# A change to a kernel

A Trainium2 kernel in raw Bass. Each change is traced through the code before it is run; then its result is given, and at the end why.

## The inputs

From the reference program:

~~~python
D_MODEL = 1024
BATCH = 1
SEQ = 512
DEPTH = 1
DEC_BATCH = 8
DEC_SEQ = 1
PAST_LEN = 4096
PAGE_SIZE = 128
HEAD_DIM = 64
N_HEADS_TOTAL = D_MODEL // HEAD_DIM
N_ATT_HEADS = N_HEADS_TOTAL // 2
N_RWKV_HEADS = N_HEADS_TOTAL - N_ATT_HEADS
ATT_WIDTH = N_ATT_HEADS * HEAD_DIM
RWKV_WIDTH = N_RWKV_HEADS * HEAD_DIM
DIL_PATTERNS = ((128, 1), (512, 4), (2048, 16))
MAX_WIN = max(w for w, _ in DIL_PATTERNS)
Q_BLOCK = 128
DECAY_LORA = max(32, int(round(1.8 * D_MODEL ** 0.5 / 32.0)) * 32)
AAA_LORA = max(32, int(round(1.8 * D_MODEL ** 0.5 / 32.0)) * 32)
GATE_LORA = max(32, int(round(0.6 * D_MODEL ** 0.8 / 32.0)) * 32)
D_FF = 256 * int(round(8 * D_MODEL / 3 / 256))
CONV_W = 3
LN_EPS = 1e-5
GN_EPS = 64e-5
ALPHA = (2.0 * DEPTH) ** 0.25
BETA = (8.0 * DEPTH) ** -0.25
RW_SPLITS = (RWKV_WIDTH, 2 * RWKV_WIDTH, 3 * RWKV_WIDTH, 3 * RWKV_WIDTH + DECAY_LORA, 3 * RWKV_WIDTH + DECAY_LORA + AAA_LORA)
IN_COLS = 3 * ATT_WIDTH + RW_COLS
~~~

The reference program's inputs, by name, type and shape:

~~~text
x_prompt: float32 [1, 512, 1024]
x_sample: float32 [8, 1, 1024]
cache_k_win: float32 [1, 8, 2048, 8, 64]
cache_v_win: float32 [1, 8, 2048, 8, 64]
state_shift: float32 [1, 8, 1024]
state_wkv: float32 [1, 8, 8, 64, 64]
state_conv: float32 [1, 8, 2, 2816]
w_in: float32 [1, 1024, 3360]
mu_shift: float32 [1, 1824]
w0: float32 [1, 512]
w_lora_up: float32 [1, 64, 512]
a0: float32 [1, 512]
a_lora_up: float32 [1, 64, 512]
g_lora_up: float32 [1, 160, 512]
k_k: float32 [1, 512]
k_a: float32 [1, 512]
r_k: float32 [1, 8, 64]
gn_w: float32 [1, 512]
gn_b: float32 [1, 512]
w_out: float32 [1, 1024, 1024]
ln1_g: float32 [1, 1024]
ln1_b: float32 [1, 1024]
w_ffn_in: float32 [1, 1024, 5632]
conv_w: float32 [1, 3, 2816]
conv_b: float32 [1, 2816]
w_ffn_out: float32 [1, 2816, 1024]
ln2_g: float32 [1, 1024]
ln2_b: float32 [1, 1024]
~~~

## The kernel

This version passes the check below. Parts that the changes do not touch are left out, as marked.

~~~python
import math
from contextlib import ExitStack
import numpy as np
import concourse.bass as bass
from concourse import mybir
F32 = mybir.dt.float32
F32R = mybir.dt.float32r
ALU = mybir.AluOpType
ACT = mybir.ActivationFunctionType
AX = mybir.AxisListType.X
P = 128
D = 1024
T = 512
B = 8
HD = 64
H = 8
AW = H * HD
KT = D // P
# ... lines 19 to 22 left out
TB = T // P
CC = AW // P
XC = T + 2 * B
XH = XC // 2
TC = T + B
TH = TC // 2
ALPHA = 2.0 ** 0.25
# ... lines 30 to 33 left out
N_ATT = 3 * CC
RW_TILES = [24, 25, 26] + list(range(N_ATT, N_ATT + 3 * CC))
J_RS, J_KS, J_VS = 3, 3 + CC, 3 + 2 * CC
SLOTS = [("r", 0), ("r", J_KS), ("r", J_KS + 1), ("r", J_KS + 2), ("r", J_KS + 3), ("a", 0), ("a", 4), ("a", 8),
# ... lines 38 to 42 left out
IN_ORDER = [i if kind == "a" else RW_TILES[i] for kind, i in SLOTS]
N_IN = len(IN_ORDER)
J_WA, J_G = 0, 1
J_V, J_K, J_KK, J_R = (3 + i * CC for i in range(4))
N_RW = N_IN - N_ATT
# ... lines 48 to 60 left out
NPAR = N_RW + 7 * CC + 4 * KT + 4 * FT + 2 + 4
NSB = 3
NKV = 3
# ... lines 64 to 66 left out
S_TICK = 10
# ... lines 68 to 75 left out
C_KK = C_A0 + CC
C_KA = C_KK + CC
# ... lines 78 to 111 left out
    before, upto = k[:, None] < t[None, :], k[:, None] <= t[None, :]
# ... lines 113 to 133 left out
def layer(nc, a):
    perm = ExitStack()
    def sem(name):
        return perm.enter_context(nc.semaphore(name))
# ... lines 138 to 141 left out
    banks = perm.enter_context(nc.psum_tensor("banks", [P, 8, 512], F32))
# ... lines 143 to 146 left out
    par = sb(perm, "par", [P, NPAR])
# ... lines 148 to 151 left out
    mixa_hi = sb(perm, "mixa_hi", [P, CC, TC], F32R)
    mixa_lo = sb(perm, "mixa_lo", [P, CC, TC], F32R)
# ... lines 154 to 172 left out
    rw = sb(mixer, "rw", [P, N_RW + CC, XC])
# ... lines 174 to 176 left out
    aa = sb(mixer, "aa", [P, CC, XC])
# ... lines 178 to 182 left out
    gath = sb(mixer, "gath", [P, CC, 6, B])
    onemka = sb(mixer, "onemka", [P, CC])
    pa = ExitStack()
    x_hi = sb(pa, "x_hi", [P, KT, XC], F32R)
    x_lo = sb(pa, "x_lo", [P, KT, XC], F32R)
# ... lines 188 to 192 left out
    pre = sb(pa, "pre", [P, 2, XC + 4])
# ... lines 194 to 201 left out
    att = sb(pa, "att", [P, N_ATT, XC])
# ... lines 203 to 219 left out
    sprob = sb(pb2, "sprob", [P, NSB, B * H])
# ... lines 221 to 229 left out
    atok = sb(pb2, "atok", [P, AW])
    ktok = sb(pb2, "ktok", [P, AW])
# ... lines 232 to 275 left out
    x_landed = [sem(f"x_landed{k}") for k in range(KT)]
# ... lines 277 to 286 left out
    const_landed = sem("const_landed")
# ... lines 288 to 291 left out
    x_hi_ready = sem("x_hi_ready")
    x_lo_ready = sem("x_lo_ready")
    in_copied = sem("in_copied")
    rw_ready = sem("rw_ready")
    pre_zero = sem("pre_zero")
# ... lines 297 to 306 left out
    a_mix_hi = sem("a_mix_hi")
# ... lines 308 to 320 left out
    s_pback = sem("s_pback")
    s_prob = sem("s_prob")
    s_pv = sem("s_pv")
    s_sum = sem("s_sum")
    s_mix_hi = sem("s_mix_hi")
# ... lines 326 to 329 left out
    lo_act = sem("lo_act")
# ... lines 331 to 342 left out
    ga_done = sem("ga_done")
# ... lines 344 to 351 left out
    y_rows_ps = sem("y_rows_ps")
# ... lines 353 to 355 left out
    bt_ps = sem("bt_ps")
    bt_done = sem("bt_done")
# ... lines 358 to 382 left out
    o_ps = sem("o_ps")
    z_ready = sem("z_ready")
# ... lines 385 to 389 left out
    gn_o = sem("gn_o")
# ... lines 391 to 396 stand in the diff
    n_root = sem("n_root")
# ... lines 398 to 416 left out
    N_CONST = 9
# ... lines 418 to 420 left out
        def own(signal):
            count[signal.name] = count.get(signal.name, 0) + 1
            engine.wait_ge(signal, count[signal.name])
# ... lines 424 to 431 left out
    def unit_of(x, u):
        return x[:, :, u * P:(u + 1) * P] if u < TB else x[:, :, T + 1:XC:2]
    def mixed(x, u):
# ... lines 435 to 440 stand in the diff
        return 2 + p if n == 0 else (2, 6)[p]
    @block.sync
    def _(sp):
        def weights(s):
            n = KT if s < N_IN else k_tiles(s - N_IN)
            if s >= 2:
                sp.wait_ge(w_hi_ready, s - 1)
                if s - 2 < N_IN:
                    sp.wait_ge(w_lo_ready, s - 1)
                else:
                    sp.wait_ge(w_late_ready, s - 1 - N_IN)
            sp.dma_start(w_raw[:, s % 2, 0:n * P], a["w"][s, :, 0:n * P]).then_inc(w_landed[s % 2], 16)
        def bias(h):
            if h >= 2:
                sp.wait_ge(a_biased, H * (h // 2))
            sp.dma_start(abias[:, h % 2, :], a["abias"][h]).then_inc(b_landed[h % 2], 16)
        def keys_of(b):
            r = b % NKV
            sp.wait_ge(kv_zero, min(b, NKV - 1) + 1)
            if b >= NKV:
                sp.wait_ge(s_red, b - NKV + 1)
            rows = a["ck"][b].rearrange("r h d -> r (h d)")
            o = r * NSB * AW
            sp.dma_start(kv[:, o:o + AW], rows[PAST - P:PAST, :]).then_inc(kv_landed[r], 16)
            sp.dma_start(kv[0:96, o + AW:o + 2 * AW], rows[PAST - 512:PAST - 128:4, :]).then_inc(kv_landed[r], 16)
            sp.dma_start(kv[0:96, o + 2 * AW:o + 3 * AW], rows[0:PAST - 512:16, :]).then_inc(kv_landed[r], 16)
        def new_key(b):
            r = b % NKV
            o = r * NSB * AW
            sp.dma_start(kv[96:97, o + AW:o + 2 * AW], srow[b:b + 1, AW:2 * AW]).then_inc(kv_landed[r], 16)
        def query(b):
            if b >= 2:
                sp.wait_ge(s_prod, b - 1)
            sp.dma_start(qs[:, b % 2, :], a["q_rows"][b:b + 1, :].broadcast_to([P, AW])).then_inc(q_landed[b % 2], 16)
        def values_of(v):
            g, t = divmod(v, NSB)
            if v == 0:
                sp.wait_ge(s_red, B)
            if v >= 2:
                sp.wait_ge(s_pv, v - 1)
            for j in range(4):
                b = 4 * g + j
                rows = a["cv"][b].rearrange("r h d -> r (h d)")
                o = (v % 2) * 4 * AW + j * AW
                if t == 0:
                    sp.dma_start(kv[:, o:o + AW], rows[PAST - P:PAST, :]).then_inc(vs_landed[v % 2], 16)
                elif t == 1:
                    sp.dma_start(kv[0:96, o:o + AW], rows[PAST - 512:PAST - 128:4, :]).then_inc(vs_landed[v % 2], 16)
                    sp.dma_start(kv[96:97, o:o + AW], srow[b:b + 1, 2 * AW:3 * AW]).then_inc(vs_landed[v % 2], 16)
# ... lines 490 to 495 stand in the diff
            sp.dma_start(t[:], a[n]).then_inc(const_landed, 16)
# ... lines 497 to 499 left out
        for s in range(2, N_IN):
# ... lines 501 to 507 left out
            if s == 25:
                sp.wait_ge(in_copied, 2 * v_slots[-1] + 2)
                sp.dma_start(a["att_out"], att[:, CC:3 * CC, :]).then_inc(att_left, 16)
        sp.wait_ge(n_spread, CC)
        sp.dma_start(low_up[:], a["own_head"]).then_inc(own_landed, 16)
        sp.wait_ge(w_hi_ready, N_IN)
        sp.wait_ge(w_lo_ready, N_IN)
        for v in range(2):
            sp.dma_start(swk[64 * v:64 * v + 64], a["swkv"][:, 32 * v:32 * v + 32, :]).then_inc(wkv_landed, 16)
        sp.wait_ge(slot_used, N_IN)
        sp.wait_ge(rw_ready, N_RW)
        sp.wait_ge(qb_done, 4 * CC)
        sp.wait_ge(a_mix_hi, CC)
# ... lines 521 to 523 left out
        keys_of(0)
# ... lines 525 to 528 left out
        query(0)
        new_key(0)
        query(1)
# ... lines 532 to 537 stand in the diff
                if q == 3:
                    continue
                sp.dma_start(svec[64 * v:64 * v + 64, q, :],
                             sixr[q * B:q * B + B, :].rearrange("b (h k) -> b h k", k=HD)).then_inc(sv_landed, 16)
# ... lines 542 to 562 stand in the diff
                         ssa[64 * v:64 * v + 64, 1, :]).then_inc(y_landed, 16)
# ... lines 564 to 572 stand in the diff
        sp.dma_start(a["wkv_out"], st[:, NCH, :]).then_inc(outs, 16)
        for l in range(6, L_FF):
            weights(N_IN + l)
        sp.wait_ge(gn_lo, NGN)
        sp.dma_start(cstate[:, :, :], a["cstate"]).then_inc(c_landed, 16)
        for l in range(L_FF, N_LATE):
            weights(N_IN + l)
        sp.wait_ge(tail_done, FT)
        sp.dma_start(a["conv_out"], tail[:, :, :]).then_inc(outs, 16)
        for half in range(2):
            for c in range(0, KT, 2):
                sp.wait_ge(ln_z, 2 * KT + KT * half + c + 2)
                sp.dma_start(a["y_out"][:, c:c + 2, span(half)], z[:, c:c + 2, span(half)]).then_inc(outs, 16)
        sp.wait_ge(outs, 16 * (3 + KT))
    @block.gpsimd
    def _(pool):
        own = settled(pool)
# ... lines 590 to 596 left out
        pool.memset(pre[:, :, 0:1], 0.0).then_inc(pre_zero, 1)
        own(pre_zero)
        pool.wait_ge(slot_used, N_IN)
        for r in range(NKV):
            pool.memset(kv[96:P, r * NSB * AW:(r + 1) * NSB * AW], 0.0).then_inc(kv_zero, 1)
            own(kv_zero)
        def products(b):
            r = b % NKV
            pool.wait_ge(kv_landed[r], 64 * (b // NKV + 1))
            pool.wait_ge(q_landed[b % 2], 16 * (b // 2 + 1))
            rows = kv[:, r * NSB * AW:(r + 1) * NSB * AW].rearrange("p (t n) -> p t n", t=NSB)
# ... lines 608 to 615 stand in the diff
            return x.unsqueeze(2).broadcast_to([P, 32, HD])
# ... lines 617 to 626 stand in the diff
        step(swt[:, :, :], vals(sval[:, :]), keys(2), ALU.mult)
        step(swk, swk, swt[:, :, :], ALU.add)
        step(swt[:, :, :], swk, keys(0), ALU.mult)
        def gate_parts(u):
# ... lines 631 to 636 left out
            pool.tensor_tensor(unit(gw_gate[:, u % 2, 0, :], u), unit(gsb, u),
                               par[:, C_GW:C_GW + CC].unsqueeze(2).broadcast_to([P, CC, w]), ALU.mult).then_inc(gn_g, 1)
# ... lines 639 to 642 left out
        def odd_low(half, i):
# ... lines 644 to 646 left out
            pool.tensor_tensor(x1_lo[:, x, span(half)], z[:, x, span(half)], x1_hi[:, x, span(half)].bitcast(F32),
                               ALU.subtract).then_inc(ln_lo_odd, 1)
# ... lines 649 to 668 left out
    def _(ac):
        own = settled(ac)
        def w_high(s):
# ... lines 672 to 674 left out
            ac.activation(w_hi[:, s % 2, :], w_raw[:, s % 2, :], ACT.Copy).then_inc(w_hi_ready, 1)
            own(w_hi_ready)
        def late_high(l):
            n, s = k_tiles(l), N_IN + l
            ac.wait_ge(w_landed[s % 2], 16 * (s // 2 + 1))
            if l < 2:
                ac.wait_ge(sw_y, 1)
            elif l < L_FF:
                ac.wait_ge(o_ps, min(4 * (l - 1), 2 * KT))
            elif l < L_FF + RING:
                ac.wait_ge(o_ps, Z_B + 2 * (l - L_FF + 1))
            elif l < L_DOWN + RING:
                ac.wait_ge(late_used, l - RING - L_FF + 1)
            else:
# ... lines 689 to 701 stand in the diff
                ac.wait_ge(half_used, s + 1)
            else:
                ac.wait_ge(slot_used, s + 1)
            lo = half * XH
            if kind == "a":
                if half == 0:
                    ac.wait_ge(x_lo_ready, KT)
                out = att[:, i, lo:lo + XH]
            else:
# ... lines 711 to 713 left out
                if r == 0:
                    ac.wait_ge(pre_zero, 1)
                out = pre[:, r % 2, 1 + lo:1 + lo + XH]
            ac.activation(out, banks[:, (2 * s + half) % 3, 0:XH], ACT.Copy).then_inc(in_copied, 1)
# ... lines 718 to 797 left out
        def rows_copy(i):
            ac.wait_ge(s_rows_ps, i + 1)
            ac.activation(srow[0:B, i * AW:(i + 1) * AW], banks[0:B, 7, :], ACT.Copy).then_inc(s_rows, 1)
            own(s_rows)
# ... lines 802 to 805 left out
        def x0_copy(n):
            for g in range(2):
                ac.wait_ge(x0_ps, 2 * n + g + 1)
                ac.activation(xx[:, 4 * g:4 * g + 4, 0, :],
                              banks[:, 4 * g, 0:256].rearrange("p (h s) -> p h s", h=4), ACT.Copy).then_inc(x0_done, 1)
                own(x0_done)
# ... lines 812 to 816 left out
        def wu_copy(n):
            for g, b in enumerate((3, 6)):
                ac.wait_ge(wu_ps, 2 * n + g + 1)
                ac.activation(nwu[:, 4 * g:4 * g + 4, :], banks[:, b, :].rearrange("p (h v) -> p h v", h=4),
                              ACT.Copy, scale=-1.0).then_inc(wu_done, 1)
                own(wu_done)
        def ny_copy(n):
            ac.wait_ge(ny_ps, n + 1)
            for j, b in enumerate((6, 2)):
                for c in range(CC):
                    x = slice(c * HD, (c + 1) * HD)
                    ins = ac.activation(nv[:, j, x], banks[:, b, x], ACT.Copy, scale=dec[:, c, 2 * n + j:2 * n + j + 1])
                ins.then_inc(nv_done, 1)
                own(nv_done)
            for j, b in enumerate((6, 2)):
                q = 2 * n + j
                ac.activation(yy[:, :, q * CH:(q + 1) * CH],
                              banks[:, b, 256:512].rearrange("p (c t) -> p c t", c=CC), ACT.Copy)\
                    .then_inc(y0_done, 1)
                own(y0_done)
# ... lines 837 to 844 stand in the diff
                own(bt_done)
        ac.wait_ge(ga_done, 1)
        ac.activation(gath[:, :, 1, :], gath[:, :, 1, :], ACT.Exp, scale=-DEC).then_inc(ga_exp, 1)
        own(ga_exp)
        ac.wait_ge(ends_in, 2 * CC)
        ac.activation(dec[:, :, :], dec[:, :, :], ACT.Exp, scale=DEC).then_inc(ends_done, 1)
# ... lines 851 to 860 stand in the diff
        for tb in range(1, TB):
            vt_copy(tb)
        for c in range(CC):
            ac.wait_ge(bo_done, c + 1)
            ac.activation(rw[:, J_V + c, :], rw[:, J_V + c, :], ACT.Identity, bias=col(C_GB + c)).then_inc(vb_done, 1)
            own(vb_done)
# ... lines 867 to 886 stand in the diff
        def gate_copy(u):
            ac.wait_ge(gate_ps, u + 1)
            if u >= 1:
                ac.wait_ge(gn_g, 2 * u)
            w = CC * (P if u < TB else B)
            ac.activation(gsb[:, 0:w], banks[:, 5, 0:w], ACT.Copy).then_inc(gn_gs, 1)
            own(gn_gs)
# ... lines 894 to 907 left out
        def gn_high(u):
# ... lines 909 to 918 stand in the diff
        own(s_mix_hi)
        ac.wait_ge(y_rows_ps, 1)
# ... lines 921 to 927 stand in the diff
        gn_root(0)
        gn_high(0)
        gate_copy(1)
        gn_square(1)
        late_high(3)
# ... lines 933 to 970 left out
        for half in range(2):
# ... lines 972 to 1016 left out
        def l2_shift(half, c):
            ac.wait_ge(ln_n, 2 * KT + KT * half + c + 1)
            ac.activation(z[:, c, span(half)], z[:, c, span(half)], ACT.Identity, bias=col(C_L2B + c)).then_inc(ln_z, 1)
# ... lines 1020 to 1033 left out
    def _(ve):
        own = settled(ve)
        chain = [0]
        def link(ins):
            chain[0] += 1
            ins.then_inc(dve, 1)
            ve.wait_ge(dve, chain[0])
        def tt(out, a0, a1, op):
            return ve.tensor_tensor(out, a0, a1, op)
        def stt(out, a0, s, a1, op0, op1):
            return ve.scalar_tensor_tensor(out, a0, s, a1, op0, op1)
        def w_low(s):
            ve.wait_ge(w_hi_ready, s + 1)
# ... lines 1047 to 1058 stand in the diff
        def shift(s):
            j = SLOTS[s][1]
            r = RW_SEQ.index(j)
            ve.wait_ge(in_copied, 2 * s + 2)
            cur, prev = pre[:, r % 2, 1:1 + XC], pre[:, r % 2, 0:XC]
            out = rw[:, place(j), :]
            link(tt(out, prev, cur, ALU.subtract))
            stt(out, out, col(C_MU + j), cur, ALU.mult, ALU.add).then_inc(rw_ready, 1)
            own(rw_ready)
        def soft(u):
# ... lines 1069 to 1075 left out
            stt(x, banks[:, 6 + u % 2, 0:n], HD ** -0.5, abias[:, h % 2, T - n:T], ALU.mult, ALU.add).then_inc(a_biased, 1)
# ... lines 1077 to 1085 left out
        def mix_lo(c):
            ve.wait_ge(a_mix_hi, c + 1)
            tt(mixa_lo[:, c, 0:T], banks[:, 5, :], mixa_hi[:, c, 0:T].bitcast(F32), ALU.subtract).then_inc(a_mix_lo, 1)
            own(a_mix_lo)
# ... lines 1090 to 1092 left out
        def decay_sums(c):
# ... lines 1094 to 1099 left out
            tt(x, x, refs[:, c, :].unsqueeze(2).broadcast_to([P, NCH, CH + 1]), ALU.subtract).then_inc(ends_in, 1)
# ... lines 1101 to 1104 left out
        def key_norm(c):
# ... lines 1106 to 1109 left out
            tt(kk2, kk2, banks[:, b:b + 2, 0:XH], ALU.mult).then_inc(kk_ap, 1)
# ... lines 1111 to 1113 left out
            link(tt(aa[:, c, :], kk, aa[:, c, :], ALU.mult))
        def transform(c):
            link(stt(yy[:, c, :], rw[:, J_R + c, :], col(C_RK + c), rw[:, J_K + c, :], ALU.mult, ALU.mult))
            ve.wait_ge(edec_done, 2 * c + 2)
            for x, e in ((rw[:, J_KK + c, 0:T], edec[:, 0, :, 0:CH]), (rw[:, J_R + c, 0:T], edec[:, 0, :, 1:CH + 1]),
                         (aa[:, c, 0:T], edec[:, 1, :, 1:CH + 1]), (rw[:, J_K + c, 0:T], edec[:, 1, :, 1:CH + 1])):
                x = x.rearrange("p (n t) -> p n t", t=CH)
# ... lines 1121 to 1131 stand in the diff
            if 3 <= s < 3 + CC:
                decay_sums(s - 3)
            if s == 7:
# ... lines 1135 to 1139 left out
                tt(kbig[:, :].rearrange("p (g t) -> p g t", g=4), knorm[:, :].unsqueeze(1).broadcast_to([P, 4, SUM]),
                   par[:, C_QUAD:C_QUAD + 4].unsqueeze(2).broadcast_to([P, 4, SUM]), ALU.mult).then_inc(n_inv, 1)
                own(n_inv)
                ve.wait_ge(lora_out, 2 * CC)
                ve.tensor_copy(gath[:, :, 1, :], yy[:, :, T + 1:XC:2]).then_inc(ga_done, 1)
# ... lines 1145 to 1148 left out
            k = s - S_TICK
            if 0 <= k < TICKS:
                for p in range(2):
                    soft(2 * k + p)
                for p in range(2):
# ... lines 1154 to 1163 stand in the diff
            hs = slice(4 * g, 4 * g + 4)
            link(tt(lower[:, hs, :, :].rearrange("p (c b) a s -> p b c (a s)", b=2),
                    banks[:, 4 * g:4 * g + 2, 0:256].rearrange("p b (c s) -> p b c s", c=2),
                    causal[:, 2 * CH:4 * CH].unsqueeze(1).unsqueeze(1).broadcast_to([P, 2, 2, 2 * CH]), ALU.mult))
            tt(xx[:, hs, 1, :], eye.unsqueeze(1).broadcast_to([P, 4, CH]), lower[:, hs, 1, :], ALU.subtract)\
# ... lines 1169 to 1236 left out
        def s_score(b):
            r = b % NKV
            ve.wait_ge(s_prod, b + 1)
            ve.tensor_reduce(sscore[:, :, b * H:(b + 1) * H],
                             kv[:, r * NSB * AW:(r + 1) * NSB * AW].rearrange("p (t h d) -> p t h d", t=NSB, d=HD),
                             AX, ALU.add).then_inc(s_red, 1)
            own(s_red)
# ... lines 1244 to 1249 left out
        def s_scaled():
            ve.wait_ge(s_exp, 1)
            link(ve.reciprocal(sstat[:, 2:3], sstat[:, 1:2]))
            ve.tensor_scalar(ssoft, ssoft, sstat[:, 2:3], None, ALU.mult).then_inc(s_prn, 1)
            own(s_prn)
        def own_heads(g):
            ve.wait_ge(own_landed, 16)
            ve.wait_ge(s_pv, NSB * (g + 1))
            tt(sown[:, g, :], banks[:, 7, :], low_up[:, :], ALU.mult).then_inc(s_own, 1)
            own(s_own)
        def state_sum(i):
            if i == 0:
                ve.wait_ge(sw_a, 1)
            else:
                ve.wait_ge(sw_a, 7)
# ... lines 1265 to 1275 stand in the diff
                if n == 0 and l == 1:
                    value_mask(0, 0)
                    value_mask(0, 1)
                if n >= 1 and l == 1:
# ... lines 1280 to 1299 stand in the diff
                for g in range(2):
# ... lines 1301 to 1305 left out
                if l == 3 and n >= 1:
# ... lines 1307 to 1317 stand in the diff
            ve.wait_ge(o_ps, (Z_A, Z_B)[half] + m + 1)
            tt(z[:, m, span(half)], z[:, m, span(half)], banks[:, 2 * (m % 2), 0:TH], ALU.add).then_inc(z_ready, 1)
            own(z_ready)
        def gn_gted(u):
            ve.wait_ge(n_sq, SQ_G + u + 1)
            ve.wait_ge(gn_g, 2 * u + 1)
            tt(unit(gyc, u), unit(banks[:, 4, :], u), unit(gw_gate[:, u % 2, 0, :], u), ALU.mult).then_inc(gn_ya, 1)
# ... lines 1325 to 1332 left out
        def gn_out(u):
            ve.wait_ge(n_spread, SP_G + u + 1)
            link(tt(unit(gyc, u), unit(gyc, u), unit(banks[:, 4, :], u), ALU.mult))
            ve.wait_ge(gn_g, 2 * u + 2)
            tt(unit(gyc, u), unit(gyc, u), unit(gw_gate[:, u % 2, 1, :], u), ALU.add).then_inc(gn_o, 1)
            own(gn_o)
        def gn_low(u):
# ... lines 1340 to 1385 stand in the diff
        gn_gted(4)
# ... lines 1387 to 1402 left out
        def ln_centre(half, i):
            ve.wait_ge(ln_mb, half + 1)
            x = z[:, 2 * i:2 * i + 2, span(half)]
            tt(x, x, across(1), ALU.subtract).then_inc(ln_c, 1)
# ... lines 1407 to 1544 left out
    def _(pe):
        def mm(out, l, r, start=True, stop=True):
            return pe.matmul(out, l, r, start=start, stop=stop)
        def in_product(s, beside):
            pe.wait_ge(w_lo_ready, s + 1)
            for half in range(2):
                g = 2 * s + half
                if g >= 3:
                    pe.wait_ge(in_copied, g - 2)
# ... lines 1554 to 1561 stand in the diff
                    if i < KT - 1:
                        beside(half, i)
                ins.then_inc(slot_used if half else half_used, 1)
        def v_tokens(c):
# ... lines 1566 to 1568 left out
            else:
                pe.wait_ge(a_pt, 2 * (S_VTOK[c] - S_TICK - 2) + 1)
# ... lines 1571 to 1660 left out
        def vt_rows(tb):
            if tb == 0:
                pe.wait_ge(rw_ready, N_RW)
            else:
                pe.wait_ge(vt_done, tb)
            for c in range(CC):
                ins = pe.transpose(banks[:, 6, c * P:(c + 1) * P], rw[:, J_V + c, tb * P:tb * P + P], ident[:, :])
            ins.then_inc(vt_ps, 1)
# ... lines 1669 to 1691 left out
        def decode_back():
            pe.wait_ge(s_prn, 1)
            for t in range(NSB):
                ins = pe.transpose(banks[:, 7, t * B * H:(t + 1) * B * H], ssoft[:, t * P:(t + 1) * P],
                                   ident[0:B * H, 0:B * H])
            ins.then_inc(s_pback, 1)
        def decode_values(v):
            g, t = divmod(v, NSB)
            landed = (4, 8, 16)[v // 2] if v % 2 == 0 else (8, 12, 16)[v // 2]
            pe.wait_ge(s_prob, 1)
            pe.wait_ge(vs_landed[v % 2], 16 * landed)
            if v == NSB:
                pe.wait_ge(s_own, 1)
            for j in range(4):
                ins = mm(banks[32 * j:32 * j + 32, 7, :], sprob[:, t, 32 * g:32 * g + 32],
                         kv[:, (v % 2) * 4 * AW + j * AW:(v % 2) * 4 * AW + (j + 1) * AW], t == 0, t == NSB - 1)
            ins.then_inc(s_pv, 1)
        def decode_sums():
            pe.wait_ge(s_own, 2)
            for g in range(2):
                for c in range(CC):
                    ins = mm(banks[:, 7, c * B + 4 * g:c * B + 4 * g + 4], sown[:, g, c * P:(c + 1) * P],
                             par[:, C_QUAD:C_QUAD + 4])
            ins.then_inc(s_sum, 1)
# ... lines 1716 to 1758 left out
        def start_inverse(n, g):
            pe.wait_ge(xt_done, 2 * n + g + 1)
            for i in range(4):
                for j in range(2):
                    ins = mm(banks[rows(1 - j), 4 * g, i * CH:(i + 1) * CH], xx[rows(j), 4 * g + i, 1, :],
                             level[rows(j), NLEV, :])
            ins.then_inc(x0_ps, 1)
# ... lines 1766 to 1851 left out
        def state_outputs(n):
# ... lines 1853 to 1855 left out
            for j in range(2):
# ... lines 1857 to 1859 left out
                for c in range(CC):
                    for p in range(2):
                        ins = mm(banks[rows(p), 2, c * P + j * CH:c * P + (j + 1) * CH], st[rows(p), q, c * HD:(c + 1) * HD],
                                 rw[rows(p), J_R + c, q * CH:(q + 1) * CH])
            ins.then_inc(yi_ps, 1)
        def to_tokens(n, i):
            if i >= 1:
                pe.wait_ge(bt_done, 3 * n + i)
            elif n == 0:
# ... lines 1869 to 1875 stand in the diff
        pe.wait_ge(in_copied, 2 * N_IN)
        pe.wait_ge(a_biased, UNITS)
        pe.wait_ge(a_pt, UNITS)
        pe.wait_ge(a_mix_hi, CC)
        pe.wait_ge(a_mix_lo, CC)
        inverse_scores(0, 0)
        inverse_scores(0, 1)
# ... lines 1883 to 1893 stand in the diff
                if n >= 1 and l <= 3:
                    (value_side, solved, step_terms)[l - 1](n - 1)
                if n >= 1 and l == 1:
# ... lines 1897 to 1904 stand in the diff
                    value_terms(n - 1)
                if (n, l) == (0, 1):
# ... lines 1907 to 1918 stand in the diff
                    if l == NLEV - 1 and g == 0 and n >= 1:
                        chain_step(2 * n - 1)
                    if l == NLEV - 1 and g == 1:
                        to_tokens(n, 0)
# ... lines 1923 to 1930 stand in the diff
            if n + 1 < TB:
                start_inverse(n + 1, 0)
# ... lines 1933 to 1939 stand in the diff
        def parts(out, l, c0, count, hi, lo, cols, first, last, beside=None):
            wh, wl = w_at(l)
            for k in range(count):
                c = slice((c0 + k) * P, (c0 + k + 1) * P)
                xh, xl = hi(k)[:, cols], lo(k)[:, cols]
                mm(out, wh[:, c], xh, first and k == 0, False)
                mm(out, wh[:, c], xl, False, False)
                ins = mm(out, wl[:, c], xh, False, last and k == count - 1)
# ... lines 1948 to 1961 stand in the diff
            if half == 0:
                pe.wait_ge(gn_lo, TB - 1)
                pe.wait_ge(z_ready, Z_A + (0 if m < 2 else m - 1))
            else:
                pe.wait_ge(gn_lo, NGN)
                pe.wait_ge(z_ready, Z_A + KT - 1 + m if m < 2 else Z_B + m - 1)
            parts(banks[:, 2 * (m % 2), 0:TH], L_RW + m // 2, CC * (m % 2), CC, lambda k: mixb_hi[:, k, :],
                  lambda k: mixb_lo[:, k, :], span(half), True, True).then_inc(o_ps, 1)
        def gate(u):
            if u == 0:
                pe.wait_ge(lo_act, 2)
# ... lines 1973 to 1998 left out
        def gn_spread(u):
# ... lines 2000 to 2004 left out
            for c in range(CC):
# ... lines 2006 to 2054 stand in the diff
            for g in range(4):
                ins = mm(banks[32 * g:32 * g + 32, at[0], at[1]:at[1] + Q], ones32[:, :], x[:, g * Q:(g + 1) * Q], first, last)
            return ins
        def spread(b, src):
            for g in range(4):
                ins = mm(banks[:, b, g * Q:(g + 1) * Q], lsel[:, g, :], src)
            return ins
        def ln_sum(half, c):
            pe.wait_ge(z_ready, (Z_A, Z_B)[half] + c + 1)
# ... lines 2064 to 2221 left out
        for half in range(2):
# ... lines 2223 to 2238 left out
def kernel(**inputs):
# ... lines 2240 to 2263 left out
    arrays.update(
        x=channel_major(np.concatenate([xp, pairs])),
        xc=channel_major(np.concatenate([xp, xs])),
        x_last=np.concatenate([xp[-1:], xs]),
        w=slots,
        par=np.concatenate(rows).T,
# ... lines 2270 to 2300 left out
~~~

## The check

Each version is built for the chip and then run in the instruction-level simulator with its race detector on. The run must end, and the outputs must be finite and agree with the reference within bounds. A version can fail by a data race, a semaphore race, a deadlock, NaN or inf, wrong values, a read of memory that it has not written, or a refusal by the build. The simulator fills memory that was never written with NaN and refuses most reads of bytes that still belong to an earlier tile.

## Change 1, to the kernel above

~~~diff
--- before.py
+++ after.py
@@ -391,6 +391,7 @@
     gn_hi = sem("gn_hi")
     gn_lo = sem("gn_lo")
     z_landed = sem("z_landed")
+    zb_landed = sem("zb_landed")
     c_landed = sem("c_landed")
     n_sq = sem("n_sq")
     n_sum = sem("n_sum")
@@ -435,6 +436,8 @@
         return x[:, :, u * P:(u + 1) * P] if u < TB else x[:, :, T:TC]
     def span(half):
         return slice(half * TH, (half + 1) * TH)
+    def attn_part(t):
+        return 2 * (t // 4) + t % 2, t // 2 % 2
     def post_bank(n, p):
         return 2 + p if n == 0 else (3, 6)[p]
     def value_bank(n, p):
@@ -490,6 +493,11 @@
                 else:
                     sp.dma_start(kv[0:96, o:o + AW], rows[0:PAST - 512:16, :]).then_inc(vs_landed[v % 2], 16)
         weights(0)
+        for half in range(2):
+            for q in range(KT // 2):
+                x = slice(half * XH, (half + 1) * XH)
+                sp.dma_start(att[:, 2 * q:2 * q + 2, x], a["x"][:, 2 * q:2 * q + 2, x])\
+                    .then_inc(x_landed[4 * half + q], 16)
         weights(1)
         for n, t in (("par", par), ("ident", ident), ("low_up", low_up), ("ksel", ksel), ("centre", centre),
                      ("ones32", ones32), ("hsel", hsel), ("level", level), ("causal", causal)):
@@ -532,6 +540,7 @@
         for b in range(1, NKV):
             keys_of(b)
             new_key(b)
+        query(2)
         sp.wait_ge(ga_row, 1)
         for v in range(2):
             for q in range(6):
@@ -542,21 +551,19 @@
             sp.dma_start(sval[64 * v:64 * v + 64, :],
                          sixr[3 * B:4 * B, :].rearrange("b (h k) -> b h k", k=HD)[:, :, 32 * v:32 * v + 32])\
                 .then_inc(sv_landed, 16)
-        for b in range(2, B):
+        for b in range(NKV, B):
             query(b)
-            if b + 1 < B:
-                keys_of(b + 1)
-                new_key(b + 1)
+            keys_of(b)
+            new_key(b)
         sp.wait_ge(att_left, 16)
         sp.dma_start(gate_up[:], a["gate_up"]).then_inc(gate_landed, 16)
         sp.dma_start(gsel[:], a["gsel"]).then_inc(sel_landed, 16)
         sp.dma_start(lsel[:], a["lsel"]).then_inc(sel_landed, 16)
-        for v in range(4):
-            values_of(v)
+        values_of(0)
+        values_of(1)
         sp.wait_ge(sw_a, 6)
         for v in range(2):
             sp.dma_start(a["swkv_out"][:, 32 * v:32 * v + 32, :], swk[64 * v:64 * v + 64]).then_inc(state_left, 16)
-        values_of(4)
         sp.wait_ge(sw_y, 1)
         for v in range(2):
             sp.dma_start(yrow[:, :].rearrange("b (h k) -> b h k", k=HD)[:, :, 32 * v:32 * v + 32],
@@ -564,9 +571,12 @@
         sp.wait_ge(state_left, 32)
         weights(N_IN)
         weights(N_IN + 1)
-        values_of(5)
-        sp.wait_ge(bt_ps, 3 * TB)
-        sp.dma_start(z[:, :, :], a["xc"]).then_inc(z_landed, 16)
+        for v in range(2, 6):
+            values_of(v)
+        sp.wait_ge(bt_ps, 3 * TB - 2)
+        sp.dma_start(z[:, 0:CC, :], a["xc"][:, 0:CC, :]).then_inc(z_landed, 16)
+        sp.wait_ge(bt_ps, 3 * TB - 1)
+        sp.dma_start(z[:, CC:KT, :], a["xc"][:, CC:KT, :]).then_inc(zb_landed, 16)
         for l in range(2, 6):
             weights(N_IN + l)
         sp.wait_ge(st_done, NCH)
@@ -608,8 +618,6 @@
             pool.tensor_tensor(rows, rows, qs[:, b % 2, :].unsqueeze(1).broadcast_to([P, NSB, AW]), ALU.mult)\
                 .then_inc(s_prod, 1)
             own(s_prod)
-        for b in range(B):
-            products(b)
         def keys(q):
             return svec[:, q, :].unsqueeze(1).broadcast_to([P, 32, HD])
         def vals(x):
@@ -617,10 +625,14 @@
         def step(out, a0, a1, op):
             pool.tensor_tensor(out, a0, a1, op).then_inc(sw_a, 1)
             own(sw_a)
+        for b in range(NKV):
+            products(b)
         pool.wait_ge(wkv_landed, 32)
         pool.wait_ge(sv_landed, 12 * 16)
         step(swt[:, :, :], swk, keys(4), ALU.mult)
         step(swk, swk, keys(1), ALU.mult)
+        for b in range(NKV, B):
+            products(b)
         pool.wait_ge(sw_sa, 1)
         step(swt[:, :, :], vals(ssa[:, 0, :]), keys(5), ALU.mult)
         step(swk, swk, swt[:, :, :], ALU.subtract)
@@ -689,13 +701,15 @@
                 ac.wait_ge(late_used, 2 * FT + l - RING - L_DOWN + 1)
             ac.activation(w_at(l)[0][:, 0:n * P], w_raw[:, s % 2, 0:n * P], ACT.Copy).then_inc(w_hi_ready, 1)
             own(w_hi_ready)
-        for k in range(KT):
-            ac.dma_start(att[:, k, :], a["x"][:, k, :]).then_inc(x_landed[k], 16)
+        ac.wait_ge(pre_zero, 1)
+        ac.activation(pre[:, 1, 0:1], pre[:, 1, 0:1], ACT.Copy)
         w_high(0)
-        for k in range(KT):
-            ac.wait_ge(x_landed[k], 16)
-            ac.activation(x_hi[:, k, :], att[:, k, :], ACT.Copy).then_inc(x_hi_ready, 1)
-            own(x_hi_ready)
+        for half in range(2):
+            for q in range(KT // 2):
+                x, t = slice(half * XH, (half + 1) * XH), slice(2 * q, 2 * q + 2)
+                ac.wait_ge(x_landed[4 * half + q], 16)
+                ac.activation(x_hi[:, t, x], att[:, t, x], ACT.Copy).then_inc(x_hi_ready, 1)
+                own(x_hi_ready)
         def evac(s, half):
             kind, i = SLOTS[s]
             if half == 0:
@@ -837,8 +851,8 @@
         def token_copy(n):
             for i in range(3):
                 ac.wait_ge(bt_ps, 3 * n + i + 1)
-                if i < 2:
-                    ac.activation((atok if i == 0 else ktok)[:, :], banks[:, 6, :], ACT.Copy).then_inc(bt_done, 1)
+                if i != 1:
+                    ac.activation((atok if i else ktok)[:, :], banks[:, 6, :], ACT.Copy).then_inc(bt_done, 1)
                 else:
                     ac.activation(rhs2[:, :, 0:HD], banks[:, 6, :].rearrange("p (h k) -> p h k", h=H), ACT.Copy)\
                         .then_inc(bt_done, 1)
@@ -851,10 +865,11 @@
         own(ends_done)
         ac.wait_ge(slot_used, N_IN)
         ac.wait_ge(a_mix_lo, CC)
-        for i in range(3):
-            rows_copy(i)
+        rows_copy(0)
+        x0_copy(0)
+        rows_copy(1)
         vt_copy(0)
-        x0_copy(0)
+        rows_copy(2)
         ac.wait_ge(ga_ps, 1)
         ac.activation(sixr[:, :], banks[0:6 * B, 7, :], ACT.Copy).then_inc(ga_row, 1)
         own(ga_row)
@@ -867,20 +882,24 @@
         ac.wait_ge(att_left, 16)
         for n in range(TB):
             if n >= 1:
+                if n == TB - 1:
+                    ac.wait_ge(s_pback, 1)
+                    ac.activation(sprob[:, :, :], banks[:, 7, 0:NSB * B * H].rearrange("p (t n) -> p t n", t=NSB),
+                                  ACT.Copy).then_inc(s_prob, 1)
+                    own(s_prob)
                 b1_copy(n - 1)
                 wu_copy(n - 1)
+                if n == TB - 1:
+                    ac.activation(rw[:, J_G:J_G + 2, :], rw[:, J_G:J_G + 2, :], ACT.Sigmoid).then_inc(lo_act, 1)
+                    own(lo_act)
                 if n == 2:
                     ac.wait_ge(s_max, 1)
                     ac.activation(ssoft, ssoft, ACT.Exp, bias=sstat[:, 0:1], accum_out=sstat[:, 1:2]).then_inc(s_exp, 1)
                     own(s_exp)
-                    ac.wait_ge(s_pback, 1)
-                    ac.activation(sprob[:, :, :], banks[:, 7, 0:NSB * B * H].rearrange("p (t n) -> p t n", t=NSB),
-                                  ACT.Copy).then_inc(s_prob, 1)
-                    own(s_prob)
+                ny_copy(n - 1)
                 if n == TB - 1:
-                    ac.activation(rw[:, J_G:J_G + 2, :], rw[:, J_G:J_G + 2, :], ACT.Sigmoid).then_inc(lo_act, 1)
-                    own(lo_act)
-                ny_copy(n - 1)
+                    late_high(0)
+                    late_high(1)
             token_copy(n)
             if n + 1 < TB:
                 x0_copy(n + 1)
@@ -909,10 +928,9 @@
             ac.wait_ge(gn_o, u + 1)
             ac.activation(mixed(mixb_hi, u), unit(gyc, u), ACT.Copy).then_inc(gn_hi, 1)
             own(gn_hi)
-        late_high(0)
-        late_high(1)
         b1_copy(TB - 1)
         wu_copy(TB - 1)
+        gate_copy(0)
         ac.wait_ge(s_sum, 1)
         ac.activation(mixa_hi[:, :, T:TC], banks[:, 7, 0:CC * B].rearrange("p (c b) -> p c b", c=CC), ACT.Copy)\
             .then_inc(s_mix_hi, 1)
@@ -921,7 +939,6 @@
         ac.activation(yy[:, :, T + 1:XC:2], banks[:, 7, CC * B:2 * CC * B].rearrange("p (c b) -> p c b", c=CC), ACT.Copy)\
             .then_inc(y_dec, 1)
         own(y_dec)
-        gate_copy(0)
         gn_square(0)
         ny_copy(TB - 1)
         late_high(2)
@@ -1047,12 +1064,12 @@
             tt(w_lo[:, s % 2, :], w_raw[:, s % 2, :], w_hi[:, s % 2, :].bitcast(F32), ALU.subtract).then_inc(w_lo_ready, 1)
             own(w_lo_ready)
         w_low(0)
-        for k in range(KT):
-            ve.wait_ge(x_hi_ready, k + 1)
-            tt(x_lo[:, k, :], att[:, k, :], x_hi[:, k, :].bitcast(F32), ALU.subtract).then_inc(x_lo_ready, 1)
-            own(x_lo_ready)
-        ve.wait_ge(const_landed, 16 * N_CONST)
-        link(ve.tensor_scalar(onemka[:, :], par[:, C_KA:C_KA + CC], -1.0, 1.0, ALU.mult, ALU.add))
+        for half in range(2):
+            for q in range(KT // 2):
+                x, t = slice(half * XH, (half + 1) * XH), slice(2 * q, 2 * q + 2)
+                ve.wait_ge(x_hi_ready, 4 * half + q + 1)
+                tt(x_lo[:, t, x], att[:, t, x], x_hi[:, t, x].bitcast(F32), ALU.subtract).then_inc(x_lo_ready, 1)
+                own(x_lo_ready)
         link(ve.memset(ones, 1.0))
         link(ve.memset(kbig[:, 0:NCH * (CH + 1):CH + 1], 0.0))
         link(ve.memset(cum[:, :, :, 0:1], 0.0))
@@ -1121,11 +1138,14 @@
                 tt(x, x, e, ALU.mult).then_inc(qb_done, 1)
                 own(qb_done)
         for s in range(N_IN + 1):
-            if s >= 1 and SLOTS[s - 1][0] == "r":
+            if s == 1:
+                ve.wait_ge(const_landed, 16 * N_CONST)
+                link(ve.tensor_scalar(onemka[:, :], par[:, C_KA:C_KA + CC], -1.0, 1.0, ALU.mult, ALU.add))
+            if 1 <= s < N_IN and SLOTS[s - 1][0] == "r":
                 shift(s - 1)
             if s + 1 < N_IN:
                 w_low(s + 1)
-            if s >= S_TICK + TB + 1 and (s - S_TICK - 1) % TB == 0:
+            if S_TICK + TB + 1 <= s < N_IN and (s - S_TICK - 1) % TB == 0:
                 mix_lo((s - S_TICK - 1) // TB - 1)
             if 2 <= s < 2 + CC:
                 key_in(s - 2)
@@ -1154,10 +1174,6 @@
                     scale(2 * k + p)
             if s in S_SHAPE:
                 transform(S_SHAPE.index(s))
-        for q, src in ((0, rw[:, J_R:J_R + CC]), (2, rw[:, J_K:J_K + CC]), (3, rw[:, J_V:J_V + CC]),
-                       (4, rw[:, J_KK:J_KK + CC]), (5, aa)):
-            ve.tensor_copy(gath[:, :, q, :], src[:, :, T + 1:XC:2]).then_inc(ga_done, 1)
-            own(ga_done)
         eye = level[:, NLEV, :]
         def inverse_start(n, g):
             ve.wait_ge(sc_ps, 2 * n + g + 1)
@@ -1265,11 +1281,16 @@
             ve.tensor_reduce(ssa[:, i, :], swt[:, :, :], AX, ALU.add).then_inc(sw_y if i else sw_sa, 1)
             own(sw_y if i else sw_sa)
         ve.wait_ge(slot_used, N_IN)
-        ve.wait_ge(a_mix_hi, CC)
+        mix_lo(CC - 1)
         ve.wait_ge(ends_done, 1)
         inverse_start(0, 0)
         inverse_start(0, 1)
+        shift(N_IN - 1)
         key_masks(0)
+        for q, src in ((0, rw[:, J_R:J_R + CC]), (2, rw[:, J_K:J_K + CC]), (3, rw[:, J_V:J_V + CC]),
+                       (4, rw[:, J_KK:J_KK + CC]), (5, aa)):
+            ve.tensor_copy(gath[:, :, q, :], src[:, :, T + 1:XC:2]).then_inc(ga_done, 1)
+            own(ga_done)
         for n in range(TB):
             for l in range(1, NLEV):
                 halves(n, l)
@@ -1280,20 +1301,19 @@
                     key_masks(n)
                 if n >= 1 and l in (2, 3):
                     value_mask(n, l - 2)
-                if n == 0 and l >= 4:
-                    s_score(l - 4)
+                if (n, l) == (0, 5):
+                    s_score(0)
                 if n == 1:
-                    s_score(l + 1)
+                    s_score(l)
                 if (n, l) == (2, 1):
-                    s_score(B - 1)
-                if (n, l) == (2, 2):
+                    state_sum(0)
+                if n == 2 and l in (2, 3):
+                    s_score(l + 4)
+                if (n, l) == (2, 4):
                     s_shifted()
-                    state_sum(0)
-                if (n, l) == (2, 3):
-                    s_scaled()
-                if (n, l) == (3, 2):
+                if (n, l) == (3, 1):
                     state_sum(1)
-                if (n, l) == (3, 3):
+                if (n, l) == (3, 4):
                     own_heads(0)
                 if l == 5 and n >= 1:
                     chain_state(2 * n - 1)
@@ -1307,11 +1327,14 @@
                     transitions(n - 1)
                 if l == 4 and n >= 1:
                     chain_state(2 * n - 2)
+                if (n, l) == (2, 4):
+                    s_scaled()
             if n >= 1:
                 add_y(n - 1)
-        def attn_sum(m, half):
-            ve.wait_ge(o_ps, 2 * m + half + 1)
-            stt(z[:, m, span(half)], z[:, m, span(half)], ALPHA, banks[:, half, 0:TH], ALU.mult, ALU.add)\
+        def attn_sum(t):
+            m, half = attn_part(t)
+            ve.wait_ge(o_ps, t + 1)
+            stt(z[:, m, span(half)], z[:, m, span(half)], ALPHA, banks[:, t % 2, 0:TH], ALU.mult, ALU.add)\
                 .then_inc(z_ready, 1)
             own(z_ready)
         def rwkv_sum(half, m):
@@ -1340,46 +1363,47 @@
             ve.wait_ge(gn_hi, u + 1)
             tt(mixed(mixb_lo, u), unit(gyc, u), mixed(mixb_hi, u).bitcast(F32), ALU.subtract).then_inc(gn_lo, 1)
             own(gn_lo)
+        ve.wait_ge(z_landed, 16)
+        attn_sum(0)
         own_heads(1)
-        ve.wait_ge(z_landed, 16)
-        attn_sum(0, 0)
+        attn_sum(1)
         ve.wait_ge(s_mix_hi, 1)
         tt(mixa_lo[:, :, T:TC], banks[:, 7, 0:CC * B].rearrange("p (c b) -> p c b", c=CC),
            mixa_hi[:, :, T:TC].bitcast(F32), ALU.subtract).then_inc(s_mix_lo, 1)
         own(s_mix_lo)
-        attn_sum(0, 1)
         transitions(TB - 1)
-        attn_sum(1, 0)
-        attn_sum(1, 1)
+        attn_sum(2)
+        attn_sum(3)
         gn_gted(0)
-        attn_sum(2, 0)
+        attn_sum(4)
         chain_state(NCH - 2)
         gn_recip(0)
-        attn_sum(2, 1)
+        attn_sum(5)
         chain_state(NCH - 1)
         add_y(TB - 1)
         gn_out(0)
         gn_low(0)
-        attn_sum(3, 0)
-        attn_sum(3, 1)
+        attn_sum(6)
+        attn_sum(7)
         gn_gted(1)
-        attn_sum(4, 0)
+        ve.wait_ge(zb_landed, 16)
+        attn_sum(8)
         gn_recip(1)
-        attn_sum(4, 1)
+        attn_sum(9)
         gn_out(1)
         gn_low(1)
-        attn_sum(5, 0)
+        attn_sum(10)
         gn_gted(2)
-        attn_sum(5, 1)
+        attn_sum(11)
         gn_recip(2)
-        attn_sum(6, 0)
+        attn_sum(12)
         gn_out(2)
         gn_low(2)
-        attn_sum(6, 1)
+        attn_sum(13)
         gn_gted(3)
-        attn_sum(7, 0)
+        attn_sum(14)
         gn_recip(3)
-        attn_sum(7, 1)
+        attn_sum(15)
         gn_out(3)
         gn_low(3)
         rwkv_sum(0, 0)
@@ -1554,8 +1578,8 @@
                 out, cols = banks[:, g % 3, 0:XH], slice(half * XH, (half + 1) * XH)
                 for i in range(KT):
                     wh, wl = (w[:, s % 2, i * P:(i + 1) * P] for w in (w_hi, w_lo))
-                    if g == 0:
-                        pe.wait_ge(x_lo_ready, i + 1)
+                    if g < 2 and i % 2 == 0:
+                        pe.wait_ge(x_lo_ready, 4 * g + i // 2 + 1)
                     mm(out, wh, x_hi[:, i, cols], i == 0, False)
                     mm(out, wh, x_lo[:, i, cols], False, False)
                     ins = mm(out, wl, x_hi[:, i, cols], False, i == KT - 1)
@@ -1869,7 +1893,7 @@
                 pe.wait_ge(vt_done, TB)
             else:
                 pe.wait_ge(y0_done, 2 * n - 1)
-            x = (aa[:, 0:CC, :], rw[:, J_K:J_K + CC, :], rw[:, J_KK:J_KK + CC, :])[i]
+            x = (rw[:, J_K:J_K + CC, :], rw[:, J_KK:J_KK + CC, :], aa[:, 0:CC, :])[i]
             for c in range(CC):
                 ins = pe.transpose(banks[:, 6, c * P:(c + 1) * P], x[:, c, n * P:n * P + P], ident[:, :])
             ins.then_inc(bt_ps, 1)
@@ -1883,11 +1907,10 @@
         key_scores(0)
         token_rows(0)
         start_inverse(0, 0)
+        start_inverse(0, 1)
         token_rows(1)
-        start_inverse(0, 1)
         vt_rows(0)
         token_rows(2)
-        vt_rows(1)
         for n in range(TB):
             for l in range(1, NLEV):
                 half_products(n, l)
@@ -1897,8 +1920,6 @@
                     key_scores(n)
                 if n >= 1 and l in (2, 3):
                     value_scores(n, l - 2)
-                if (n, l) == (2, 4):
-                    decode_back()
                 if n >= 1 and l == 4:
                     if n >= 2:
                         chain_step(2 * n - 2)
@@ -1907,12 +1928,14 @@
                     value_scores(0, 0)
                     value_scores(0, 1)
                     gathered()
-                if (n, l) in ((0, 2), (0, 3)):
-                    vt_rows(l)
-                if (n, l) == (2, 5):
-                    decode_values(0)
-                if n == 3 and l != 3:
-                    decode_values((1, 2, 0, 3, 4)[l - 1])
+                    vt_rows(1)
+                if (n, l) == (0, 2):
+                    vt_rows(2)
+                    vt_rows(3)
+                if n == 3 and l <= 3:
+                    decode_values(l - 1)
+                if (n, l) == (3, 5):
+                    decode_values(3)
                 for g in range(2):
                     if l == NLEV - 1 and n + 1 < TB:
                         inverse_scores(n + 1, g)
@@ -1923,8 +1946,10 @@
                     full_products(n, l, g)
                 if n == 0 and l >= 2:
                     bonus(l - 2)
-                if (n, l) == (2, 1):
+                if (n, l) == (2, 3):
                     decode_scores()
+                if (n, l) == (2, 5):
+                    decode_back()
             to_tokens(n, 1)
             if n >= 1:
                 state_outputs(n - 1)
@@ -1933,7 +1958,6 @@
             to_tokens(n, 2)
             if n + 1 < TB:
                 start_inverse(n + 1, 1)
-        decode_values(NKV + 2)
         pe.wait_ge(d_done, 2 * (NLEV - 1) * TB)
         pe.wait_ge(st_done, NCH - 2)
         pe.wait_ge(yi_done, TB - 1)
@@ -1948,14 +1972,14 @@
                 if beside and k < count - 1:
                     beside(k)
             return ins
-        def attn_out(m, half):
-            n = 2 * m + half
+        def attn_out(t):
+            m, half = attn_part(t)
             pe.wait_ge(w_late_ready, m // 2 + 1)
-            if n >= 2:
-                pe.wait_ge(z_ready, n - 1)
-            if n == 1:
+            if t >= 2:
+                pe.wait_ge(z_ready, t - 1)
+            if t == 2:
                 pe.wait_ge(s_mix_lo, 1)
-            parts(banks[:, half, 0:TH], m // 2, CC * (m % 2), CC, lambda k: mixa_hi[:, k, :], lambda k: mixa_lo[:, k, :],
+            parts(banks[:, t % 2, 0:TH], m // 2, CC * (m % 2), CC, lambda k: mixa_hi[:, k, :], lambda k: mixa_lo[:, k, :],
                   span(half), True, True).then_inc(o_ps, 1)
         def rwkv_out(half, m):
             pe.wait_ge(w_late_ready, L_RW + m // 2 + 1)
@@ -2006,49 +2030,51 @@
                 ins = mm(banks[:, 4, c * w:(c + 1) * w], gsel[:, c, :], grs[:, 0:w])
             ins.then_inc(n_spread, 1)
         value_side(TB - 1)
-        decode_sums()
-        attn_out(0, 0)
+        decode_values(4)
+        attn_out(0)
         solved(TB - 1)
-        attn_out(0, 1)
+        decode_values(5)
+        attn_out(1)
         gate(0)
         step_terms(TB - 1)
+        decode_sums()
+        attn_out(2)
         pe.wait_ge(y_landed, 32)
         for c in range(CC):
             ins = pe.transpose(banks[:, 7, CC * B + c * B:CC * B + (c + 1) * B], yrow[:, c * P:(c + 1) * P],
                                ident[0:B, 0:B])
         ins.then_inc(y_rows_ps, 1)
-        attn_out(1, 0)
-        attn_out(1, 1)
+        attn_out(3)
         gn_centre(0)
         value_terms(TB - 1)
-        attn_out(2, 0)
+        attn_out(4)
         chain_step(NCH - 2)
         gn_var(0)
-        attn_out(2, 1)
+        attn_out(5)
         chain_step(NCH - 1)
         state_outputs(TB - 1)
         gn_spread(0)
-        attn_out(3, 0)
+        attn_out(6)
         gate(1)
-        attn_out(3, 1)
+        attn_out(7)
         gn_centre(1)
-        attn_out(4, 0)
+        attn_out(8)
         gn_var(1)
-        attn_out(4, 1)
+        attn_out(9)
         gn_spread(1)
         gate(2)
-        attn_out(5, 0)
+        attn_out(10)
         gn_centre(2)
-        attn_out(5, 1)
+        attn_out(11)
         gn_var(2)
-        attn_out(6, 0)
+        attn_out(12)
         gn_spread(2)
         gate(3)
-        attn_out(6, 1)
+        attn_out(13)
         gn_centre(3)
-        attn_out(7, 0)
+        attn_out(14)
         gn_var(3)
-        attn_out(7, 1)
+        attn_out(15)
         gn_spread(3)
         gate(4)
         def chunk_sums(at, x, first, last):
~~~

### Trace

1. Inventory, in diff order.
- New semaphore `zb_landed`; new `attn_part(t)`.
- SP loads `att` in eight pieces (2 tiles by half of XC) on `x_landed[4*half+q]`; ACT no longer does.
- `query(2)` moves before the `ga_row` wait; the key loop becomes `range(NKV, B)`.
- `values_of(2..5)` move behind `weights(N_IN+1)`; the `z` load splits at CC behind `bt_ps` 10 and 11.
- Pool: `products(0..2)`, two state steps, then `products(3..7)`.
- ACT: a dummy Copy on `pre[:, 1, 0:1]`, piecewise `x_hi`, swapped `token_copy` targets, moved `rows_copy`, `sprob`, Sigmoid, `late_high(0/1)`, `gate_copy(0)`.
- VE: piecewise `x_lo`, later const wait, `mix_lo(CC-1)`, last `shift` and `gath` copies after the loop, decode steps re-timed, `attn_sum(t)`.
- PE: matching waits, `vt_rows`, `decode_*`, `to_tokens` order, `attn_out(t)`.

2. Input load. Pieces half 0, q 0..3 use semaphores 0..3; half 1 uses 4..7; each gets one DMA of 16 and ACT waits 16. `x_hi_ready` runs 1..8 and VE waits `4 * half + q + 1`. PE at g=0 waits 1,2,3,4 at i=0,2,4,6; at g=1 it waits 5..8. Odd i uses the second tile of an already awaited piece. `evac` of an "a" slot overwrites `att` only after `x_lo_ready` KT = 8, still the total.

3. Dummy Copy. It waits `pre_zero` 1, so the read is initialised. It writes column 0 of slot 1 with no increment; is `shift` ordered after it? `shift` waits `in_copied`, incremented by a later ACT instruction, and the Trainium skill calls ACT a strict FIFO. `evac` writes from column 1 on, so nothing else overlaps. No cycle appears: the pool memset stands near the head of its queue, though lines 590-596 are left out.

4. Constants. The wait now sits at s == 1, before `shift(0)`, the first printed VE reader of `par`. At s == 0 the printed work is `w_low(1)`. SP issues the constants after `weights(1)` with no wait.

5. `mix_lo` and the last shift. With N_IN = 27 the loop hits s = 15, 19, 23 for c = 0, 1, 2; the excluded s = 27 is replaced by `mix_lo(CC - 1)`. PE and ACT wait `a_mix_lo` 4, and VE reaches it before waiting on anything of `inverse_start`. `shift(N_IN - 1)` follows `inverse_start(0, 1)`. Could PE need it earlier? The printed wait `rw_ready, N_RW` is in `vt_rows(0)`, after both `start_inverse` calls, which wait only `xt_done`; bodies of `inverse_scores` and `key_scores` are left out. Whether the last slot is "r" is also left out. Could `lower`, `xx` or `srow` share bytes with `pre`, now read later? The allocation lines that would tell are left out; this stays open as the main unseen risk.

6. Opening ACT and PE order. PE: rows 0, inverse 0, inverse 1, rows 1, vt 0, rows 2. ACT: rows 0, x0 (both), rows 1, vt 0, rows 2. The two orders agree. Then ACT waits `ga_ps`; PE reaches `gathered()` at (0,1), and the `gath` copies on VE precede `halves(0,1)`. `vt_rows(1)` waits `vt_done` 1, already given; rows 2 and 3 wait 2 and 3, given by ACT after `ga_row`.

7. Pool and keys. `query(2)` waits `s_prod` 1, given by `products(0)`, whose `kv_landed[0]` 64 is four DMAs. `products(0..2)` need only transfers issued before the `ga_row` wait. Then `sv_landed` needs 10 + 2 = 12 DMAs. b = 3: `keys_of` waits `s_red` 1 from (0,5); b = 5: `s_red` 3, from (1,2); b = 7: `s_red` 5, from (1,5). VE scores 1..5 at n = 1, 6 at (2,2), 7 at (2,3). `state_sum(0)` at (2,1) needs `sw_a` 1, which pool gives before `products(3)`. `state_sum(1)` needs 7: two steps, then five more.

8. Decode softmax. PE `decode_scores` ends (2,3), after `full_products`; VE's `s_score(7)` precedes its full part there. `s_shifted` at (2,4) releases ACT's Exp, which now blocks `ny_copy(1)`. Does VE need `ny_copy(1)` before that? `chain_state(2)` and `s_scaled` come later in (2,4), and `value_terms(1)` is PE's (2,4). `transitions(1)` at (2,3) has a left-out body; nothing printed ties it to `nv_done`. `decode_back` ends (2,5) after `s_prn`; `sprob` is copied at n = 3 before (3,1) needs `s_prob`.

9. Values. SP: v = 0, 1, then `sw_a` 6, `sw_y` from (3,1), `state_left`, weights 27 and 28 (which need only first-phase counts 26 and 27), then v = 2..5. v = 2 waits `s_pv` 1, v = 5 waits `s_pv` 4 from (3,5). Thresholds 4, 8, 8, 12, 16, 16 times 16 match the DMA counts. `decode_values(3)` waits `s_own` 1 from VE (3,4), after `s_pv` 3. ACT's early `late_high(0)` waits `w_landed` and `sw_y`, both from before; its destination overlay is left out, but its stated guard is unchanged.

10. Token order. PE gives J_K, J_KK, aa; ACT sends i=0 to `ktok`, i=1 to `rhs2`, i=2 to `atok`: consistent. `bt_done` still counts three. Bank 6 stays guarded by `bt_done, 3 * n + i` and `y0_done`.

11. `z` split. `bt_ps` 10 is after the n = 3 read of J_K, 11 after J_KK. The location of `z` is left out. If it lies over J_K and J_KK, these tiles are adjacent (7..10, 11..14), 4224 floats against 8·520 = 4160; the first 2080 lie inside J_K's 2112, the rest end inside J_KK. PE reads of the same tiles for earlier scores precede in PE order. The reorder fits exactly that layout.

12. `attn_part`: t = 0..3 gives (0,0), (1,0), (0,1), (1,1); t = 8 gives (4,0); t = 15 gives (7,1). All sixteen appear once. Bank t % 2 is refilled after `z_ready` t-1, meaning `attn_sum(t-2)`. Decode columns lie only in half 1, first at t = 2, where `s_mix_lo` is awaited. `zb_landed` is awaited before t = 8, the first m >= 4. `late_high`'s `o_ps` 4*(l-1) still means a finished pair of m.

13. Tail cycle check. PE: values 4, out 0, solved, values 5, out 1, gate 0, step terms, `decode_sums`, out 2. VE: sum 0, `own_heads(1)` (`s_pv` 6), sum 1, `s_mix_hi`. ACT: `wu_copy`, `gate_copy(0)`, then `s_sum`. Each wait points backward. Bank 7 is rewritten by the `yrow` transposes only after out 2, hence after `s_mix_lo` and both reads.

14. Weighing. No printed line yields a fault. The riskiest new access is the split load into `z`, closed for printed readers by `bt_ps, 3 * TB - 1` and the matching `to_tokens` order. What remains is aliasing of `pre` with buffers written before the last shift. The forecast is a pass.

Verdict before the run: it passes the check (chance of passing: 77 in 100).

### Result

The version passed the check.

## Why change 1 passed

A near version failed with a data race:

~~~text
PsumBankConflict: PSUM bank conflict (core 0): Activation READ(banks) and the earlier PE WRITE(banks) both use PSUM bank 7, partitions 0-31, and nothing orders them: the earlier instruction is PE instruction #3450 and engine Activation is only synchronized with PE instructions through #3446.
Prior Instruction I-8674 :  PE Matmult out=[dt.float32@banks_set+3640:[[4096, 128], [1, 8]]] in=[dt.float32@ident_set:[[128, 8], [1, 8]], dt.float32@yrow_set+384:[[512, 8], [1, 128]]] start_tensor_calc=True stop_tensor_calc=True is_transpose=True tile_size=(32, 128) tile_position=(0, 0)  update:S[y_rows_ps]++1
[cut]
~~~

From that version to this one:

~~~diff
--- before.py
+++ after.py
@@ -2039,4 +2039,5 @@
         step_terms(TB - 1)
         decode_sums()
+        attn_out(2)
         pe.wait_ge(y_landed, 32)
         for c in range(CC):
@@ -2044,5 +2045,4 @@
                                ident[0:B, 0:B])
         ins.then_inc(y_rows_ps, 1)
-        attn_out(2)
         attn_out(3)
         gn_centre(0)
~~~

The place that the near version breaks is PSUM bank 7 in the tail. `decode_sums()` fills its columns 0 to 31. ACT copies them into `mixa_hi` after `s_sum`, and VE reads them again for `mixa_lo` before incrementing `s_mix_lo`. PE then writes columns 32 to 63 of the same bank with the `yrow` transposes, whose only own wait is `pe.wait_ge(y_landed, 32)`.

The order comes from `attn_out(2)` standing before those transposes. Its `if t == 2:` branch holds `pe.wait_ge(s_mix_lo, 1)`, so PE passes only after both reads.

The near version put `attn_out(2)` behind the transposes. The message names the transpose at offset 3640, which is 7·512 + 56, the one for c = 3, PE #3450. It says Activation is synchronized only through #3446, likely the last `decode_sums` matmul. The Activation read is not named; likely it is the `mixa_hi` copy, because the other tail read of bank 7 waits `y_rows_ps`. The columns are disjoint, but the message reports by bank and partitions, and the Trainium skill's page on PSUM says two engines on one bank and quadrant collide even at disjoint columns. VE's read would lose its order too (no report of it is shown).

On a chip. No chip run of this version is shown, and a pass in the simulator leaves that open.

The trace in hindsight. The forecast was right. Step 13 decided it: the transposes come "only after out 2, hence after `s_mix_lo` and both reads", which is the line the near version loses. Step 14 ranked the `z` split as riskiest instead, so the deciding line got one sentence.

Step 7 is false in "b = 7: `s_red` 5, from (1,5)". Five increments are scores 0 to 4, and `s_score(l)` at n = 1 gives score 4 at (1,4). Three smaller slips do not change the forecast: in step 1 `values_of(5)` already stood behind `weights(N_IN + 1)`, so only v = 2 to 4 moved; in step 4 the first printed VE reader of `par` is the `onemka` instruction right after the wait, not `shift(0)`; and in step 8 the Exp stood before `ny_copy(n - 1)` in the old code too, so that blocking is not new.

Steps 5 and 11 rested on left-out allocation lines. The pass settles, for the simulator only, the open doubt about `pre` aliasing and shows no race on the split `z` load; it does not show where `z` lies.

To carry over. When PE work in a tail is reordered, check for each write into a PSUM bank that other engines still read which wait on the PE queue stands before it, even if that wait sits inside a neighbouring call and the columns are disjoint.
